# A change to a kernel

A Trainium2 kernel in raw Bass. Each change is traced through the code before it is run; then its result is given, and at the end why.

## The inputs

From the reference program:

~~~python
D_MODEL = 1024
BATCH = 1
SEQ = 256
DEPTH = 2
GRID_W = 64
CTX_LEN = 256
A_HEAD_DIM = 64
A_HEADS = D_MODEL // (2 * A_HEAD_DIM)
A_KV_HEADS = A_HEADS // 4
WINDOW = 128
A_BLOCK = WINDOW
ROPE_BASE = 10000.0
ROPE_AXIS = A_HEAD_DIM // 2
B_DV = 64
B_DK = B_DV // 2
B_HEADS = D_MODEL // (4 * B_DV)
GLA_RANK = 16
GLA_TAU = 16.0
GLA_CHUNK = 16
C_DH = 64
C_HEADS = D_MODEL // (4 * C_DH)
MLSTM_CHUNK = 64
MLSTM_CONV = 3
A_OUT = A_HEADS * A_HEAD_DIM
A_KV = A_KV_HEADS * A_HEAD_DIM
B_KW = B_HEADS * B_DK
B_VW = B_HEADS * B_DV
C_W = C_HEADS * C_DH
MIX_WIDTH = A_OUT + B_VW + C_W
IN_SPLITS = (A_OUT, A_KV, A_KV, B_KW, B_KW, B_VW, B_VW, GLA_RANK, GLA_RANK, C_W, C_W, C_W, 4 * C_HEADS, C_W)
IN_WIDTH = A_OUT + 2 * A_KV + 2 * B_KW + 2 * B_VW + 2 * GLA_RANK + 4 * C_W + 4 * C_HEADS
D_FF = 2816
FFN_RES = 0.5
N_MOD = 9
EPS = 1e-6
kernel_name = 'hybrid_headgroup_diffusion_block'
_drawn_inputs = setup_inputs
def setup_inputs(seed: int = 0) -> dict:
    key = jax.random.key(seed)
    ks = jax.random.split(key, 24)
    def nrm(k, shape, s):
        return jax.random.normal(k, shape, jnp.float32) * s
    n_l = DEPTH
    return {
        'x': nrm(ks[0], (BATCH, SEQ, D_MODEL), 1.0),
        'c': nrm(ks[1], (BATCH, D_MODEL), 1.0),
        'ctx': nrm(ks[2], (BATCH, CTX_LEN, D_MODEL), 1.0),
        'c_ctx': nrm(ks[3], (D_MODEL,), 1.0),
        'ada_w': nrm(ks[4], (n_l, D_MODEL, N_MOD * D_MODEL), D_MODEL ** -0.5),
        'ada_b': nrm(ks[5], (n_l, N_MOD * D_MODEL), 0.02),
        'norm_g': 1.0 + nrm(ks[6], (n_l, 6, D_MODEL), 0.02),
        'ffn1_wg': nrm(ks[7], (n_l, D_MODEL, D_FF), D_MODEL ** -0.5),
        'ffn1_wu': nrm(ks[8], (n_l, D_MODEL, D_FF), D_MODEL ** -0.5),
        'ffn1_wd': nrm(ks[9], (n_l, D_FF, D_MODEL), D_FF ** -0.5),
        'ffn2_wg': nrm(ks[10], (n_l, D_MODEL, D_FF), D_MODEL ** -0.5),
        'ffn2_wu': nrm(ks[11], (n_l, D_MODEL, D_FF), D_MODEL ** -0.5),
        'ffn2_wd': nrm(ks[12], (n_l, D_FF, D_MODEL), D_FF ** -0.5),
        'w_in': nrm(ks[13], (n_l, D_MODEL, IN_WIDTH), D_MODEL ** -0.5),
        'b_in': nrm(ks[14], (n_l, IN_WIDTH), 0.02),
        'w_out': nrm(ks[15], (n_l, MIX_WIDTH, D_MODEL), MIX_WIDTH ** -0.5),
        'attn_sink': nrm(ks[16], (n_l, A_HEADS), 0.5),
        'gla_w_alpha': nrm(ks[17], (n_l, 2, GLA_RANK, B_KW), GLA_RANK ** -0.5),
        'gla_b_alpha': nrm(ks[18], (n_l, 2, B_KW), 0.1),
        'gla_norm': 1.0 + nrm(ks[19], (n_l, B_VW), 0.02),
        'mlstm_conv': nrm(ks[20], (n_l, MLSTM_CONV, 2 * C_W), MLSTM_CONV ** -0.5),
        'mlstm_f_bias': jnp.linspace(3.0, 6.0, C_HEADS, dtype=jnp.float32) + nrm(ks[21], (n_l, 2, C_HEADS), 0.1),
        'mlstm_norm': 1.0 + nrm(ks[22], (n_l, C_W), 0.02),
    }
def setup_inputs(seed=0):
    import zlib
    import numpy as np
    out = dict(_drawn_inputs(seed))
    spreads = {}
    factors = {}
    for name, (base, spread) in spreads.items():
        noise = np.random.default_rng([zlib.crc32(name.encode()), seed]).standard_normal(out[name].shape)
        drawn = base * np.exp(spread * noise) if base else spread * noise
        out[name] = jnp.asarray(drawn.astype(out[name].dtype))
    for name, factor in factors.items():
        out[name] = (out[name] * factor).astype(out[name].dtype)
    return out
~~~

## The kernel

This version passes the check below. Parts that the changes do not touch are left out, as marked.

~~~python
import math
from contextlib import ExitStack
import concourse.bass as bass
from concourse import mybir
ALU = mybir.AluOpType
ACT = mybir.ActivationFunctionType
F32 = mybir.dt.float32
F32R = mybir.dt.float32r
U32 = mybir.dt.uint32
AX_X = mybir.AxisListType.X
P = 128
DM = 1024
KT = DM // P
LAT = 256
CTX = 256
TOK = LAT + CTX
TT = TOK // P
DEPTH = 2
D_FF = 2816
FT = D_FF // P
N_MOD = 9
MOD_TILES = N_MOD * KT
# ... lines 23 to 29 left out
A_HEADS, A_DIM, A_GROUPS = 8, 64, 2
B_HEADS, B_DK, B_DV = 4, 32, 64
C_HEADS, C_DIM = 4, 64
RANK, TAU = 16, 16.0
FFN_RES = 0.5
NEG = -1e30
COL_Q, COL_K, COL_V = 0, 512, 640
# ... lines 37 to 41 left out
             + [COL_MQ, COL_MQ + P, COL_MK, COL_MK + P, COL_MV, COL_MV + P, COL_K, COL_V, COL_GK, COL_GV, COL_GV + P])
T_Q, T_GQ, T_GG, T_OG, T_MQ, T_MV, T_K, T_V, T_GK, T_GV, T_SMALL = 0, 4, 5, 7, 9, 13, 15, 16, 17, 18, 20
# ... lines 44 to 49 stand in the diff
V_GLAN = V_CONV + 12
V_MLN = V_GLAN + 2
V_BA = V_MLN + 2
N_VEC2 = V_BA + 2
LEVELS = [128, 64, 32, 16, 8, 4, 2, 1]
# ... lines 55 to 60 stand in the diff
        BIAS_RUNS.append([_j, _col, 1])
def blocks_before(layer, mods):
# ... lines 63 to 65 left out
COLUMNS_FREE = [FIRST_BLOCKS] + [TURN[z - 1][1] for z in range(1, 3 * DEPTH)]
def weight_units():
# ... lines 68 to 79 stand in the diff
                        mlstm_f_bias, mlstm_norm, k_ident, k_rot, k_swap, k_cos, k_sin, k_band, k_level, k_sel, out):
    units = weight_units()
    with ExitStack() as stack:
        cursor = [(nc.sbuf_base + 63) // 64 * 64]
        def sized(shape, dt):
            return (math.prod(shape[1:]) * 4 + 31) // 32 * 32
# ... lines 86 to 91 left out
        def overlay(start, size, tensors):
            made, offset = [], start
            for name, shape, dt in tensors:
                made.append(place(name, shape, dt, offset))
                offset += sized(shape, dt)
            assert offset <= start + size, (tensors[0][0], offset - start, size)
            return made
        ROWB = KT * TOK * 4
        H = own("H", [P, KT, TOK])
        U_AT, U_SIZE = cursor[0], 2 * ROWB
        cursor[0] += U_SIZE
        HT_AT, HT_SIZE = cursor[0], 2 * FT * TOK * 4
        cursor[0] += HT_SIZE
        raw = [own(f"raw{s}", [P, 2 * KT * P]) for s in range(2)]
        w_hi = [own(f"w_hi{s}", [P, 2 * KT * P], F32R) for s in range(2)]
        w_lo = [own(f"w_lo{s}", [P, 2 * KT * P], F32R) for s in range(2)]
# ... lines 108 to 112 left out
        tmp_b = [own(f"tmp_b{i}", [P, TOK]) for i in range(2)]
        sq_sum = tmp_b[0]
        rstd = own("rstd", [P, TOK])
        ident = own("ident", [P, P])
# ... lines 117 to 127 left out
        (rows_x, rows_c, *rest) = overlay(HT_AT, HT_SIZE, [
            ("rows_x", [P, TT, DM], F32), ("rows_c", [2 * KT, P], F32),
# ... lines 130 to 154 stand in the diff
        gla_x, gla_kq = [gx0, gx1], [gk0, gk1]
        gla_z = gk0
# ... lines 157 to 163 left out
        bank = [stack.enter_context(nc.psum_tensor(f"bank{i}", [P, 512], F32)) for i in range(8)]
        ada_acc = bank[6]
        def sem(name):
            return stack.enter_context(nc.semaphore(name))
        raw_loaded = [sem(f"raw_loaded{s}") for s in range(2)]
        hi_ready = [sem(f"hi_ready{s}") for s in range(2)]
        lo_ready = [sem(f"lo_ready{s}") for s in range(2)]
# ... lines 171 to 176 left out
        (c_loaded, x_loaded, ones_ready, eps_ready, rows_cleared, rows_loaded, c_silu, c_turned, c_ready, x_turned, x_copied,
         rows_turned, vec_ready, out_turned, out_copied, out_stored, mix_cleared, mix_loaded) = (
            sem(n) for n in ("c_loaded", "x_loaded", "ones_ready", "eps_ready", "rows_cleared", "rows_loaded", "c_silu",
                             "c_turned", "c_ready", "x_turned", "x_copied", "rows_turned", "vec_ready",
                             "out_turned", "out_copied", "out_stored", "mix_cleared", "mix_loaded"))
# ... lines 182 to 190 stand in the diff
               "p_ready", "num_done", "hid_step", "ml_ln", "ml_sqrt", "y_tok_ready", "yt_turned", "yt_full", "yt_hi", "yt_ready")
# ... lines 192 to 195 left out
        def wait(eng, semaphore, value):
            if not (isinstance(value, int) and value <= 0):
                eng.wait_ge(semaphore, value)
# ... lines 199 to 209 stand in the diff
            if n >= len(units):
# ... lines 211 to 222 left out
        def products(acc, wh, wl, xh, xl, first, last):
            nc.tensor.matmul(acc, wh, xh, start=first, stop=False)
            nc.tensor.matmul(acc, wh, xl, start=False, stop=False)
            return nc.tensor.matmul(acc, wl, xh, start=False, stop=last)
        def tile_of(buf, at, k):
            return buf[:, at + k * P:at + (k + 1) * P]
        def columns(o):
            return bank[7] if FIRST_BLOCKS <= o and any(a <= o < b for a, b in BESIDE.values()) else bank[3]
        def quarter(o, r):
            n = QUARTERS * (o - FIRST_BLOCKS) + r
# ... lines 233 to 239 stand in the diff
        block = stack.enter_context(nc.Block())
        @block.sync
        def _(sp):
# ... lines 243 to 275 left out
            def tiles(n, src, runs):
                s = n % 2
                sp.wait_ge(lo_ready[s], n // 2)
                for at, col, m in runs:
                    dst = raw[s][:, at // P * P * KT:(at // P + 1) * P * KT].rearrange("p (k c) -> p k c", k=KT)
                    sp.dma_start(dst[:, :, at % P:at % P + m], src[:, :, col:col + m]).then_inc(raw_loaded[s], 16)
            for layer in range(DEPTH):
# ... lines 283 to 294 stand in the diff
                sp.wait_ge(out_copied, 2 * t + 2)
                sp.dma_start(out[0, t * P:(t + 1) * P, :], Y_ffn[:, 2 * t:2 * t + 2, :].rearrange("p a b -> p (a b)"))\
# ... lines 297 to 299 left out
        def _(pool):
# ... lines 301 to 310 left out
            def vectors():
# ... lines 312 to 315 left out
                for la in range(DEPTH):
                    v1, v2, b = rows_v[2 * la], rows_v[2 * la + 1], b_in[la]
                    parts = [(v1[0:MOD_TILES, :], ada_b[la].rearrange("(j p) -> j p", p=P)),
                             (v1[MOD_TILES:MOD_TILES + 6 * KT, :], norm_g[la].rearrange("n (k p) -> (n k) p", p=P)),
                             (v2[T_SMALL:T_SMALL + 1, 0:2 * RANK], b[COL_RANK:COL_RANK + 2 * RANK].rearrange("(a p) -> a p", a=1)),
                             (v2[T_SMALL:T_SMALL + 1, GATE_ROW:GATE_ROW + 4 * C_HEADS],
                              b[COL_GATE:COL_GATE + 4 * C_HEADS].rearrange("(a p) -> a p", a=1)),
                             (v2[V_CONV:V_CONV + 12, :], mlstm_conv[la].rearrange("w (j p) -> (w j) p", p=P)),
# ... lines 324 to 329 stand in the diff
                        pool.dma_start(dst, src).then_inc(rows_loaded, 16)
            def mixer_constants(layer):
                pool.wait_ge(post["ss_done"], 3 * layer + 1)
# ... lines 333 to 340 stand in the diff
                                 (w_alpha[0:RANK, 0, :], gla_w_alpha[layer, 0]),
# ... lines 342 to 393 left out
        def _(act):
# ... lines 395 to 463 left out
            def project(layer, m):
                n0 = first_unit["in", layer]
                for t in range(N_PROJ):
# ... lines 467 to 471 left out
                    nc.scalar.activation(proj[0:rows, t, 0:T], bank[t % 4][0:rows, 0:T], ACT.Identity,
                                         bias=vec2[layer][0:rows, t:t + 1]).then_inc(m["proj_ready"], 1)
            def attention(layer, m, NQ):
# ... lines 475 to 503 stand in the diff
                nc.scalar.activation(z, gla_z[:].rearrange("p a t -> p (a t)"), ACT.Abs).then_inc(m["gla_act"], 1)
                act.wait_ge(m["gla_act"], 1)
                nc.scalar.activation(z, z, ACT.Exp, scale=-1.0).then_inc(m["gla_act"], 1)
                act.wait_ge(m["gla_act"], 2)
                nc.scalar.activation(z, z, ACT.Ln, bias=1.0).then_inc(m["gla_act"], 1)
                def put(lev):
                    dst = gla_pair if lev == 0 else gla_diag
                    for h in range(B_HEADS):
                        act.wait_ge(m["gla_mm"], B_HEADS * lev + h + 1)
                        nc.scalar.activation(dst[:, h, :, :].rearrange("p a b -> p (a b)")[:, 0:T],
                                             bank[(lev % 2) * 4 + h][:, 0:T], ACT.Copy).then_inc(m["gla_put_act"], 1)
# ... lines 515 to 576 left out
            def gates_and_conv(layer, m, T):
# ... lines 578 to 581 left out
                nc.scalar.activation(proj[:, T_GG:T_GG + 2, 0:T], proj[:, T_GG:T_GG + 2, 0:T], ACT.Silu).then_inc(m["qk_ready"], 1)
                nc.scalar.activation(proj[:, T_OG:T_OG + 2, 0:T], proj[:, T_OG:T_OG + 2, 0:T], ACT.Sigmoid).then_inc(m["qk_ready"], 1)
# ... lines 584 to 591 stand in the diff
                    nc.scalar.activation(u_hi[:, f, 0:T], src, ACT.Copy).then_inc(m["yt_hi"], 1)
# ... lines 593 to 642 left out
        def _(dve):
# ... lines 644 to 732 left out
            def modulation(o):
                layer, b = ADA_ORDER[o]
                at = b // 2 * KT + b % 2 * 4
                bias, gain = (vec1[layer][:, w, at:at + 4].unsqueeze(2).to_broadcast([P, 4, 2]) for w in range(2))
# ... lines 737 to 741 left out
                nc.vector.tensor_tensor(this, this, gain, ALU.mult).then_inc(mod_done, 1)
            def attention(layer, m, NQ):
# ... lines 744 to 792 stand in the diff
                    dve.wait_ge(m["rot_done"], b + 1)
# ... lines 794 to 803 left out
            def gla(layer, m, T):
# ... lines 805 to 820 left out
                nc.vector.tensor_scalar(proj[:, T_GQ, 0:T], proj[:, T_GQ, 0:T], B_DK ** -0.5, None, ALU.mult).then_inc(m["gla_q"], 1)
                dve.wait_ge(m["gla_cum_ready"], 4)
                nc.vector.tensor_scalar(bt_col[:, 0:1], gla_cum[:, 0, TOK - 1:TOK], 1.0 / TAU, None, ALU.mult).then_inc(m["gla_bt"], 1)
                nc.vector.tensor_scalar(bt_col[:, 1:2], gla_cum[:, 1, LAT:LAT + 1], 1.0 / TAU, None, ALU.mult).then_inc(m["gla_bt"], 1)
# ... lines 825 to 836 left out
                def put(lev):
                    for h in range(B_HEADS):
                        dve.wait_ge(m["gla_mm"], B_HEADS * lev + h + 1)
                        dve.wait_ge(m["gla_put_act"], B_HEADS + h + 1)
                        wait(dve, m["gla_put"], B_HEADS * (lev - 3) + h + 1)
                        nt = T // P
                        nc.vector.copy_predicated(gla_diag[:, h, 0:nt, :],
                                                  level_mask[:, lev - 2, :].bitcast(U32).unsqueeze(1).to_broadcast([P, nt, P]),
                                                  bank[(lev % 2) * 4 + h][:, 0:T].rearrange("p (a b) -> p a b", b=P))\
                            .then_inc(m["gla_put"], 1)
# ... lines 847 to 864 left out
                for cols, tile in ((slice(0, LAT), T_GQ), (slice(LAT, TOK), T_GK)):
                    nc.vector.tensor_tensor(kq[:, :, cols], gla_x[0][:, :, cols],
                                            proj[:, tile, cols].unsqueeze(1).to_broadcast([P, 2, LAT]), ALU.mult)\
# ... lines 868 to 874 stand in the diff
                    if ready is not None:
# ... lines 876 to 914 left out
            def mlstm(layer, m, T):
# ... lines 916 to 927 left out
                def scans(out_t, in_t, op0, base):
                    for part in range(2):
                        for d in range(2):
# ... lines 931 to 938 left out
                            if op0 == ALU.mult:
                                ins = nc.vector.tensor_tensor_scan(o, one, x, first, ALU.mult, ALU.add)
                            else:
                                ins = nc.vector.tensor_tensor_scan(o, x, x, first, ALU.max, ALU.max)
# ... lines 943 to 946 left out
                dve.wait_ge(m["gate_row"], 10)
# ... lines 948 to 954 stand in the diff
                    dve.wait_ge(m["num_done"], x + 1)
# ... lines 956 to 973 left out
                for x in range(2 * C_HEADS):
# ... lines 975 to 990 left out
                    nc.vector.scalar_tensor_tensor(W[:, 2, :, :], bank[b0 + 1][:].rearrange("p (s t) -> p s t", s=2),
                                                   C_DIM ** -0.5, W[:, 2, :, :], ALU.mult, ALU.mult).then_inc(m["p_ready"], 1)
                    if x >= 1:
# ... lines 994 to 1008 stand in the diff
                    gate = T_GG + f - 4
                    nc.vector.scalar_tensor_tensor(tmp_b[f % 2][:, 0:T], bank[f][:, 0:T], vec2[layer][:, gain:gain + 1],
                                                   proj[:, gate, 0:T], ALU.mult, ALU.mult).then_inc(m["yt_full"], 1)
# ... lines 1012 to 1047 left out
        def _(pe):
# ... lines 1049 to 1162 left out
            def project_out(layer, m, z, T):
                n0 = first_unit["out", layer]
                pe.wait_ge(m["yt_ready"], KT)
                for u in range(KT // 2):
                    s = begin(n0 + u)
# ... lines 1168 to 1174 stand in the diff
            def attention(layer, m, NQ):
                pe.wait_ge(m["proj_ready"], N_PROJ)
# ... lines 1177 to 1180 left out
                def mlstm_values(g, b):
                    for tt in range(2 * g, 2 * g + 2):
                        for v in range(2):
                            at = (tt % 2 * 2 + v) * P
# ... lines 1185 to 1234 stand in the diff
                    if 1 <= i <= N:
# ... lines 1236 to 1241 stand in the diff
                for lev in range(len(LEVELS) + 1):
# ... lines 1243 to 1282 left out
            def mlstm(layer, m, T):
# ... lines 1284 to 1323 left out
                for x in range(2 * C_HEADS):
# ... lines 1325 to 1329 left out
                    nc.tensor.matmul(bank[6][:], ident[0:64, row:row + 1].to_broadcast([64, P]), g_max[:], start=True, stop=True)                        .then_inc(m["g_done"], 1)
                    if x >= 1:
                        numerators(x - 1)
# ... lines 1333 to 1341 stand in the diff
            nc.tensor.transpose(bank[0][:, 0:2 * KT], rows_c[:], ident[0:2 * KT, 0:2 * KT]).then_inc(c_turned, 1)
            pe.wait_ge(x_loaded, 32)
            pe.wait_ge(c_ready, 1)
            for k in range(KT):
                wait(pe, x_copied, k - 3)
                for tt in range(TT):
                    last = nc.tensor.transpose(bank[k % 4][:, tt * P:(tt + 1) * P], rows_x[:, tt, k * P:(k + 1) * P], ident[:])
# ... lines 1349 to 1355 stand in the diff
                    nc.tensor.transpose(bank[4][:, at:at + P], rows_v[2 * la + v][:], ident[:]).then_inc(rows_turned, 1)
# ... lines 1357 to 1391 left out
    ident = np.eye(P, dtype=np.float32)
    rot = np.zeros((P, P), np.float32)
    swap = np.zeros((P, P), np.float32)
# ... lines 1395 to 1408 left out
    band = np.stack([np.where(j <= i, 0.0, NEG), np.where(j >= i, 0.0, NEG)]).astype(np.float32)
# ... lines 1410 to 1417 left out
def kernel(**inputs):
# ... lines 1419 to 1428 left out
    for name, a in arrays.items():
        args.append(nc.dram_tensor(name, a.shape, _mybir.dt.from_np(a.dtype), kind="ExternalInput").ap())
    for i, (shape, dtype) in enumerate(_OUTS):
        dt = _mybir.dt.from_np(_np.dtype(dtype))
        args.append(nc.dram_tensor(f"out_{i}_dram", shape, dt, kind="ExternalOutput").ap())
# ... lines 1434 to 1437 left out
~~~

## The check

Each version is built for the chip and then run in the instruction-level simulator with its race detector on. The run must end, and the outputs must be finite and agree with the reference within bounds. A version can fail by a data race, a semaphore race, a deadlock, NaN or inf, wrong values, a read of memory that it has not written, or a refusal by the build. The simulator fills memory that was never written with NaN and refuses most reads of bytes that still belong to an earlier tile.

## Change 1, to the kernel above

~~~diff
--- before.py
+++ after.py
@@ -44,6 +44,8 @@
 LAT_ONLY = 10
 N_PROJ = 21
 V_TILES = [T_V, T_GV, T_GV + 1]
+Q_TILES = A_HEADS // A_GROUPS
+MIX_LOADS = 13
 GATE_ROW = 32
 V_ADA, V_NORM = 0, MOD_TILES
 V_BIN, V_CONV = 0, N_PROJ
@@ -55,6 +57,8 @@
 MASKED = LEVELS[2:]
 BIAS_RUNS = []
 for _j, _col in enumerate(TILE_COLS):
+    if _j < T_GQ:
+        continue
     if BIAS_RUNS and BIAS_RUNS[-1][1] + P * BIAS_RUNS[-1][2] == _col:
         BIAS_RUNS[-1][2] += 1
     else:
@@ -68,12 +72,13 @@
     units = []
     for layer in range(DEPTH):
         for q in range(2):
-            units += [(f"gu{q}", layer, 2 * KT * P)] * FT
-            units += [(f"dn{q}", layer, FT // 2 * P)] * (2 * KT)
+            units += [(f"gu{q}", layer, 2 * KT * P, 2)] * FT
+            units += [(f"dn{q}", layer, FT // 2 * P, 2)] * (2 * KT)
             if q == 0:
-                units += [("in", layer, 2 * KT * P)] * (N_PROJ // 2)
-                units += [("small", layer, KT * P)]
-                units += [("out", layer, 2 * KT * P)] * (KT // 2)
+                units += [("in", layer, 2 * KT * P, 4)] * (Q_TILES // 2)
+                units += [("in", layer, 2 * KT * P, 2)] * (N_PROJ // 2 - Q_TILES // 2)
+                units += [("small", layer, KT * P, 2)]
+                units += [("out", layer, 2 * KT * P, 3)] * (KT // 2)
     return units
 def hybrid_block_kernel(nc, x, c, ctx_in, c_ctx, ada_w, ada_b, norm_g, ffn1_wg, ffn1_wu, ffn1_wd, ffn2_wg, ffn2_wu,
                         ffn2_wd, w_in, b_in, w_out, attn_sink, gla_w_alpha, gla_b_alpha, gla_norm, mlstm_conv,
@@ -130,25 +135,29 @@
             *((f"rows_v{i}", [P, P], F32) for i in range(2 * DEPTH)),
             *((f"ada_first{g}", [P, KT, BLOCK], F32) for g in range(FIRST_BLOCKS))])
         rows_v, ada_first = rest[:2 * DEPTH], rest[2 * DEPTH:]
-        (proj, v_tok, vm_tok, y_tok, rot, swap, cos, sin, band, level_mask, w_alpha, sink, gate_sel, f_bias,
+        (proj, v_tok, vm_tok, y_tok, y_att, rot, cos, sin, band, level_mask, w_alpha, sink, gate_sel, f_bias,
          gla_cross) = overlay(HT_AT, HT_SIZE, [
              ("proj", [P, N_PROJ, TOK], F32), ("v_tok", [P, TT, 3 * P], F32),
-             ("vm_tok", [P, TT, C_HEADS, C_DIM + 1], F32), ("y_tok", [P, TT, DM], F32), ("rot", [P, P], F32),
-             ("swap", [P, P], F32), ("cos", [P, LAT], F32), ("sin", [P, LAT], F32), ("band", [P, 2, P], F32),
+             ("vm_tok", [P, TT, C_HEADS, C_DIM + 1], F32), ("y_tok", [P, TT, DM // 2], F32),
+             ("y_att", [P, Q_TILES, TOK], F32), ("rot", [P, P], F32), ("cos", [P, LAT], F32), ("sin", [P, LAT], F32), ("band", [P, 2, P], F32),
              ("level_mask", [P, len(MASKED) + 1, P], F32), ("w_alpha", [2 * RANK, 2, P], F32),
              ("sink", [P, A_HEADS], F32), ("gate_sel", [GATE_ROW + 4 * C_HEADS, 2, 64], F32),
              ("f_bias", [64, 1], F32), ("gla_cross", [P, B_HEADS, 2, LAT], F32)])
+        CROSS_AT = HT_AT + sum(sized(t, F32) for t in (
+            [P, N_PROJ, TOK], [P, TT, 3 * P], [P, TT, C_HEADS, C_DIM + 1], [P, TT, DM // 2], [P, Q_TILES, TOK], [P, P],
+            [P, LAT], [P, LAT], [P, 2, P], [P, len(MASKED) + 1, P], [P, 2, P], [P, A_HEADS], [P, 2, 64], [P, 1]))
+        (att_mask,) = overlay(CROSS_AT, ROWB // 2, [("att_mask", [P, 2, TOK], F32)])
         (gla_pair,) = overlay(HT_AT, HT_SIZE, [("gla_pair", [P, B_HEADS, TT, P], F32)])
         hid, hid_tmp = overlay(HT_AT, HT_SIZE, [("hid", [P, TT, C_HEADS, C_DIM], F32), ("hid_tmp", [P, TT, C_DIM], F32)])
         (qk_conv,) = overlay(ADA_AT, ROWB // 2, [("qk_conv", [P, 4, TOK], F32)])
         n_att = A_HEADS * TT
         (rope_tmp,) = overlay(U_AT, U_SIZE, [("rope_tmp", [P, 5, LAT], F32)])
-        (k_swapped, prob0, prob1, prob2, pt0, pt1, row_max, neg_max, row_sum, sink_exp, neg_sink) = overlay(
-            U_AT, U_SIZE, [("k_swapped", [P, TOK], F32), *((f"probs{i}", [P, TOK], F32) for i in range(3)),
-                           *((f"probs_t{i}", [P, 4, P], F32) for i in range(2)),
+        (prob0, prob1, pt0, pt1, den_inv, row_max, neg_max, row_sum, sink_exp, neg_sink) = overlay(
+            U_AT, U_SIZE, [*((f"probs{i}", [P, A_GROUPS, TOK], F32) for i in range(2)),
+                           *((f"probs_t{i}", [P, A_GROUPS, TOK], F32) for i in range(2)), ("den_inv", [P, TOK], F32),
                            *((n, [P, n_att], F32) for n in ("row_max", "neg_max", "row_sum", "sink_exp")),
                            ("neg_sink", [P, A_HEADS], F32)])
-        probs, probs_t = [prob0, prob1, prob2], [pt0, pt1]
+        probs, probs_t = [prob0, prob1], [pt0, pt1]
         (gla_cum, gx0, gx1, gk0, gk1, gla_diag, bt_col) = overlay(U_AT, U_SIZE, [
             *((n, [P, 2, TOK], F32) for n in ("gla_cum", "gla_x0", "gla_x1", "gla_kq0", "gla_kq1")),
             ("gla_diag", [P, B_HEADS, TT, P], F32), ("bt_col", [P, 2], F32)])
@@ -182,9 +191,9 @@
         NORM = ("sq_ready", "sq_used", "rms_ready", "rstd_ready", "scaled", "moded", "uhi_ready", "u_ready")
         GATED = ("silu_ready", "prod_ready", "hthi_ready", "ht_ready")
         POST = ("y_ready", "ysq_ready", "ysq_added", "ss_done", "ss_rms", "ss_rstd", "y_scaled", "h_added")
-        MIX = ("proj_ready", "v_turned", "v_ready", "vm_ready", "rot_done", "rope_step", "swap_done",
-               "swap_ready", "score", "max_step", "exp_done", "turned", "pt_ready", "pv_done", "o_ready", "sink_step",
-               "sink_done", "gla_z_mm", "gla_z_ready", "gla_act", "gla_la", "gla_cum_ready", "gla_bt", "gla_q",
+        MIX = ("proj_ready", "v_turned", "v_ready", "vm_ready", "rot_done", "rope_step", "score", "max_step",
+               "exp_done", "turned", "pt_act", "pt_dve", "pv_done", "sink_step", "sink_sum", "sink_done", "den_step",
+               "den_turned", "den_ready", "att_ready", "gla_z_mm", "gla_z_ready", "gla_act", "gla_la", "gla_cum_ready", "gla_bt", "gla_q",
                "gla_xk", "gla_xq", "gla_ex", "gla_k", "gla_qs", "gla_mm", "gla_put_act", "gla_put", "gla_cx",
                "gla_cqk", "gla_cmm", "gla_cput", "gla_o", "gla_ln", "gla_sqrt", "conv", "qk_ready", "gate_mm",
                "gate_row", "gate_act", "gate_turned", "gate_col", "kq_done", "g_done", "xg_ready", "w_ready",
@@ -199,11 +208,13 @@
         def steps(eng, count, body):
             for i in range(count):
                 body(i)
+        def loads_by(n):
+            return sum(units[o][3] for o in range(n % 2, n + 1, 2))
         def split_hi(act, n, i=0, per=1):
             if n >= len(units):
                 return
             s, k, size = n % 2, n // 2 + per * i, units[n][2]
-            act.wait_ge(raw_loaded[s], 32 * k + 32)
+            act.wait_ge(raw_loaded[s], 16 * loads_by(n + 2 * per * i))
             wait(act, unit_used[s], k)
             nc.scalar.activation(w_hi[s][:, 0:size], raw[s][:, 0:size], ACT.Copy).then_inc(hi_ready[s], 1)
         def split_lo(dve, n, i=0, per=1):
@@ -233,7 +244,7 @@
             return n % 2, n // 2
         ffn_w = {0: (ffn1_wg, ffn1_wu, ffn1_wd), 1: (ffn2_wg, ffn2_wu, ffn2_wd)}
         first_unit = {}
-        for n, (kind, layer, _) in enumerate(units):
+        for n, (kind, layer, _, _) in enumerate(units):
             first_unit.setdefault((kind, layer), n)
         def width(layer, part):
             return LAT if layer == DEPTH - 1 and part > 0 else TOK
@@ -283,12 +294,27 @@
                 gate_up(layer, 0)
                 down(layer, 0)
                 src = w_in[layer].rearrange("(k p) f -> p k f", p=P)
-                for u in range(N_PROJ // 2):
+                q_src = src[:, :, COL_Q:COL_Q + A_HEADS * A_DIM].rearrange("p k (g j d) -> p k g j d", g=A_GROUPS, j=Q_TILES)
+                for u in range(Q_TILES // 2):
+                    s = (first_unit["in", layer] + u) % 2
+                    sp.wait_ge(lo_ready[s], (first_unit["in", layer] + u) // 2)
+                    for w in range(2):
+                        for g in range(A_GROUPS):
+                            dst = raw[s][:, w * DM:(w + 1) * DM].rearrange("p (k g d) -> p k g d", k=KT, g=A_GROUPS)
+                            sp.dma_start(dst[:, :, g, :], q_src[:, :, g, 2 * u + w, :]).then_inc(raw_loaded[s], 16)
+                for u in range(Q_TILES // 2, N_PROJ // 2):
                     tiles(first_unit["in", layer] + u, src, [(0, TILE_COLS[2 * u], P), (P, TILE_COLS[2 * u + 1], P)])
                 tiles(first_unit["small", layer], src, [(0, COL_RANK, 2 * RANK), (GATE_ROW, COL_GATE, 4 * C_HEADS)])
-                src = w_out[layer].rearrange("(k p) f -> p k f", p=P)
+                att_rows = w_out[layer][0:A_HEADS * A_DIM].rearrange("(g j d) f -> g d j f", g=A_GROUPS, j=Q_TILES)
+                other_rows = w_out[layer][A_HEADS * A_DIM:DM].rearrange("(k p) f -> p k f", p=P)
                 for u in range(KT // 2):
-                    tiles(first_unit["out", layer] + u, src, [(0, 2 * u * P, P), (P, (2 * u + 1) * P, P)])
+                    s = (first_unit["out", layer] + u) % 2
+                    sp.wait_ge(lo_ready[s], (first_unit["out", layer] + u) // 2)
+                    dst = raw[s][:].rearrange("p (k c) -> p k c", k=KT)
+                    for g in range(A_GROUPS):
+                        sp.dma_start(dst[g * A_DIM:(g + 1) * A_DIM, 0:Q_TILES, :], att_rows[g][:, :, u * 2 * P:(u + 1) * 2 * P])\
+                            .then_inc(raw_loaded[s], 16)
+                    sp.dma_start(dst[:, Q_TILES:KT, :], other_rows[:, :, u * 2 * P:(u + 1) * 2 * P]).then_inc(raw_loaded[s], 16)
                 gate_up(layer, 1)
                 down(layer, 1)
             for t in range(LAT // P):
@@ -324,6 +350,9 @@
                              (v2[V_GLAN:V_GLAN + 2, :], gla_norm[la].rearrange("(j p) -> j p", p=P)),
                              (v2[V_MLN:V_MLN + 2, :], mlstm_norm[la].rearrange("(j p) -> j p", p=P)),
                              (v2[V_BA:V_BA + 2, :], gla_b_alpha[la])]
+                    for g in range(A_GROUPS):
+                        parts.append((v2[T_Q:T_Q + Q_TILES, g * A_DIM:(g + 1) * A_DIM],
+                                      b[COL_Q + g * Q_TILES * A_DIM:COL_Q + (g + 1) * Q_TILES * A_DIM].rearrange("(j d) -> j d", d=A_DIM)))
                     for j, col, m in BIAS_RUNS:
                         parts.append((v2[j:j + m, :], b[col:col + m * P].rearrange("(a p) -> a p", p=P)))
                     for dst, src in parts:
@@ -333,8 +362,9 @@
                 nc.gpsimd.memset(w_alpha[:], 0.0).then_inc(mix_cleared, 1)
                 nc.gpsimd.memset(f_bias[:], 0.0).then_inc(mix_cleared, 1)
                 nc.gpsimd.memset(vm_tok[:, :, :, C_DIM:C_DIM + 1], 1.0).then_inc(mix_cleared, 1)
-                pool.wait_ge(mix_cleared, 3 * layer + 3)
-                for dst, src in ((rot[:], k_rot), (swap[:], k_swap), (cos[:], k_cos), (sin[:], k_sin),
+                nc.gpsimd.memset(att_mask[:], 0.0).then_inc(mix_cleared, 1)
+                pool.wait_ge(mix_cleared, 4 * layer + 4)
+                for dst, src in ((rot[:], k_rot), (att_mask[:, 0, P:2 * P], k_band[0]), (att_mask[:, 1, 0:P], k_band[1]), (cos[:], k_cos), (sin[:], k_sin),
                                  (band[:], k_band.rearrange("b p k -> p b k")),
                                  (level_mask[:], k_level.rearrange("l p k -> p l k")),
                                  (gate_sel[GATE_ROW:GATE_ROW + 4 * C_HEADS, :, :], k_sel),
@@ -475,29 +505,38 @@
                 for tt in range(TT):
                     act.wait_ge(m["v_turned"], tt + 1)
                     nc.scalar.activation(v_tok[:, tt, :], bank[3 + tt][:, 0:3 * P], ACT.Copy).then_inc(m["v_ready"], 1)
-                act.wait_ge(m["swap_done"], 1)
-                nc.scalar.activation(k_swapped[:], bank[1][:], ACT.Copy).then_inc(m["swap_ready"], 1)
-                N = A_HEADS * NQ
                 def turned(i):
-                    qb = i // A_HEADS
+                    W = TOK if i // Q_TILES < 2 else CTX
+                    act.wait_ge(m["turned"], 2 * i + 1)
+                    wait(act, m["pv_done"], i - 1)
+                    nc.scalar.activation(probs_t[i % 2][:, 0, 0:W], bank[4][:, 0:W], ACT.Copy).then_inc(m["pt_act"], 1)
+                def sink_terms(qb):
+                    act.wait_ge(m["sink_sum"], qb + 1)
+                    at = slice(qb * A_HEADS, (qb + 1) * A_HEADS)
+                    nc.scalar.activation(sink_exp[:, at], sink_exp[:, at], ACT.Exp).then_inc(m["sink_done"], 1)
+                def denominators(qb):
+                    act.wait_ge(m["den_turned"], qb + 1)
+                    wait(act, m["att_ready"], qb)
+                    nc.scalar.activation(den_inv[:], bank[7][:], ACT.Copy).then_inc(m["den_ready"], 1)
+                N = Q_TILES * NQ
+                for i in range(N):
+                    qb = i // Q_TILES
                     W = TOK if qb < 2 else CTX
-                    act.wait_ge(m["turned"], i + 1)
-                    wait(act, m["pv_done"], i - 1)
-                    nc.scalar.activation(probs_t[i % 2][:].rearrange("p a b -> p (a b)")[:, 0:W], bank[4 + i % 2][:, 0:W],
-                                         ACT.Copy).then_inc(m["pt_ready"], 1)
-                for i in range(N):
-                    qb = i // A_HEADS
-                    W = TOK if qb < 2 else CTX
-                    act.wait_ge(m["max_step"], 2 * i + 2)
-                    wait(act, m["turned"], i - 2)
-                    nc.scalar.activation(probs[i % 3][:, 0:W], bank[(i % 2) * 2 + i // 2 % 2][:, 0:W], ACT.Exp,
-                                         bias=neg_max[:, i:i + 1], scale=A_DIM ** -0.5,
-                                         accum_out=row_sum[:, i:i + 1]).then_inc(m["exp_done"], 1)
+                    for g in range(A_GROUPS):
+                        e = 2 * i + g
+                        act.wait_ge(m["max_step"], 3 * i + 3)
+                        scores = probs[i % 2][:, g, 0:W] if qb < 2 else bank[2 * (i % 2) + g][:, 0:W]
+                        nc.scalar.activation(probs[i % 2][:, g, 0:W], scores, ACT.Exp, bias=neg_max[:, e:e + 1],
+                                             scale=A_DIM ** -0.5, accum_out=row_sum[:, e:e + 1]).then_inc(m["exp_done"], 1)
+                    if i % Q_TILES == 0 and qb > 0:
+                        sink_terms(qb - 1)
                     if i >= 1:
                         turned(i - 1)
+                    if i % Q_TILES == 2 and qb > 0:
+                        denominators(qb - 1)
+                sink_terms(NQ - 1)
                 turned(N - 1)
-                act.wait_ge(m["sink_step"], 2)
-                nc.scalar.activation(sink_exp[:, 0:N], sink_exp[:, 0:N], ACT.Exp).then_inc(m["sink_done"], 1)
+                denominators(NQ - 1)
             def gla(layer, m, T):
                 z = gla_x[0][:].rearrange("p a t -> p (a t)")
                 act.wait_ge(m["gla_z_ready"], 2)
@@ -584,8 +623,9 @@
             def turn_y(layer, m, T):
                 for f in range(KT):
                     if f < 4:
-                        act.wait_ge(m["yt_turned"], f + 1)
-                        src = bank[f][:, 0:T]
+                        act.wait_ge(m["att_ready"], T // P)
+                        act.wait_ge(m["y_tok_ready"], 2 * (T // LAT))
+                        src = y_att[:, f, 0:T]
                     else:
                         act.wait_ge(m["yt_full"], f - 3)
                         src = tmp_b[f % 2][:, 0:T]
@@ -744,49 +784,66 @@
                 for g in range(2):
                     dve.wait_ge(m["v_turned"], TT + g + 1)
                     nc.vector.tensor_copy(vm_tok[:, 2 * g:2 * g + 2, :, 0:C_DIM],
-                                          bank[[7, 2][g]][:].rearrange("p (t h d) -> p t h d", t=2, d=C_DIM))\
+                                          bank[7 - g][:].rearrange("p (t h d) -> p t h d", t=2, d=C_DIM))\
                         .then_inc(m["vm_ready"], 1)
                     if g == 0:
                         rope(layer, m)
-                dve.wait_ge(mix_loaded, 16 * 12 * (layer + 1))
+                dve.wait_ge(mix_loaded, 16 * MIX_LOADS * (layer + 1))
                 nc.vector.tensor_scalar(neg_sink[:], sink[:], -1.0, None, ALU.mult).then_inc(m["sink_step"], 1)
                 dve.wait_ge(m["sink_step"], 1)
-                N = A_HEADS * NQ
-                def put(i):
-                    qb, h = i // A_HEADS, i % A_HEADS
-                    dve.wait_ge(m["pv_done"], i + 1)
-                    nc.vector.tensor_copy(y_tok[:, qb, h * A_DIM:(h + 1) * A_DIM], bank[6 + i % 2][:, 0:A_DIM])\
-                        .then_inc(m["o_ready"], 1)
+                N = Q_TILES * NQ
+                def turned(i):
+                    W = TOK if i // Q_TILES < 2 else CTX
+                    dve.wait_ge(m["turned"], 2 * i + 2)
+                    wait(dve, m["pv_done"], i - 1)
+                    nc.vector.tensor_copy(probs_t[i % 2][:, 1, 0:W], bank[5][:, 0:W]).then_inc(m["pt_dve"], 1)
+                def sink_sums(qb):
+                    at = slice(qb * A_HEADS, (qb + 1) * A_HEADS)
+                    nc.vector.tensor_tensor(sink_exp[:, at].rearrange("p (j g) -> p j g", g=A_GROUPS),
+                                            neg_max[:, at].rearrange("p (j g) -> p j g", g=A_GROUPS),
+                                            sink[:].rearrange("p (g j) -> p j g", g=A_GROUPS), ALU.add).then_inc(m["sink_sum"], 1)
+                def inverses(qb):
+                    at = slice(qb * A_HEADS, (qb + 1) * A_HEADS)
+                    dve.wait_ge(m["sink_done"], qb + 1)
+                    nc.vector.tensor_tensor(row_sum[:, at], row_sum[:, at], sink_exp[:, at], ALU.add).then_inc(m["den_step"], 1)
+                    dve.wait_ge(m["den_step"], 2 * qb + 1)
+                    nc.vector.reciprocal(row_sum[:, at], row_sum[:, at]).then_inc(m["den_step"], 1)
+                def outputs(qb):
+                    dve.wait_ge(m["den_ready"], qb + 1)
+                    dve.wait_ge(m["pv_done"], Q_TILES * (qb + 1))
+                    nc.vector.tensor_tensor(y_att[:, :, qb * P:(qb + 1) * P], bank[6][:].rearrange("p (j q) -> p j q", q=P),
+                                            den_inv[:].rearrange("p (j q) -> p j q", q=P), ALU.mult).then_inc(m["att_ready"], 1)
                 for i in range(N):
-                    qb, h = i // A_HEADS, i % A_HEADS
+                    qb, j = i // Q_TILES, i % Q_TILES
                     W = TOK if qb < 2 else CTX
-                    dve.wait_ge(m["score"], i + 1)
-                    nc.vector.tensor_reduce(row_max[:, i:i + 1], bank[(i % 2) * 2 + i // 2 % 2][:, 0:W], AX_X,
-                                            ALU.max).then_inc(m["max_step"], 1)
-                    dve.wait_ge(m["max_step"], 2 * i + 1)
-                    nc.vector.tensor_scalar(neg_max[:, i:i + 1], row_max[:, i:i + 1], -A_DIM ** -0.5, neg_sink[:, h:h + 1],
-                                            ALU.mult, ALU.min).then_inc(m["max_step"], 1)
-                    if i >= 3:
-                        put(i - 3)
-                for i in range(N - 3, N):
-                    put(i)
-                dve.wait_ge(m["max_step"], 2 * N)
-                by_head = neg_max[:, 0:N].rearrange("p (q h) -> p q h", h=A_HEADS)
-                nc.vector.tensor_tensor(sink_exp[:, 0:N].rearrange("p (q h) -> p q h", h=A_HEADS), by_head,
-                                        sink[:].unsqueeze(1).to_broadcast([P, NQ, A_HEADS]), ALU.add).then_inc(m["sink_step"], 1)
-                dve.wait_ge(m["sink_done"], 1)
-                nc.vector.tensor_tensor(row_sum[:, 0:N], row_sum[:, 0:N], sink_exp[:, 0:N], ALU.add).then_inc(m["sink_step"], 1)
-                dve.wait_ge(m["sink_step"], 3)
-                nc.vector.reciprocal(row_sum[:, 0:N], row_sum[:, 0:N]).then_inc(m["sink_step"], 1)
-                dve.wait_ge(m["sink_step"], 4)
-                dve.wait_ge(m["o_ready"], N)
-                for qb in range(NQ):
-                    y = y_tok[:, qb, 0:A_HEADS * A_DIM].rearrange("p (h d) -> p h d", d=A_DIM)
-                    nc.vector.tensor_tensor(y, y, row_sum[:, qb * A_HEADS:(qb + 1) * A_HEADS].unsqueeze(2)
-                                            .to_broadcast([P, A_HEADS, A_DIM]), ALU.mult).then_inc(m["sink_step"], 1)
-                dve.wait_ge(m["sink_step"], 4 + NQ)
+                    for g in range(A_GROUPS):
+                        e = 2 * i + g
+                        b = bank[2 * (i % 2) + g]
+                        dve.wait_ge(m["score"], e + 1)
+                        if qb < 2:
+                            wait(dve, m["turned"], e - 3)
+                            nc.vector.tensor_tensor_reduce(probs[i % 2][:, g, :], b[:], att_mask[:, qb, :], 1.0, NEG, ALU.add,
+                                                           ALU.max, row_max[:, e:e + 1]).then_inc(m["max_step"], 1)
+                        else:
+                            nc.vector.tensor_reduce(row_max[:, e:e + 1], b[:, 0:W], AX_X, ALU.max).then_inc(m["max_step"], 1)
+                    dve.wait_ge(m["max_step"], 3 * i + 2)
+                    nc.vector.scalar_tensor_tensor(neg_max[:, 2 * i:2 * i + 2], row_max[:, 2 * i:2 * i + 2], -A_DIM ** -0.5,
+                                                   neg_sink[:].rearrange("p (g j) -> p j g", g=A_GROUPS)[:, j, :], ALU.mult, ALU.min)\
+                        .then_inc(m["max_step"], 1)
+                    if i >= 1:
+                        turned(i - 1)
+                    if j == 0 and qb > 0:
+                        inverses(qb - 1)
+                    if j == Q_TILES - 1:
+                        dve.wait_ge(m["max_step"], 3 * i + 3)
+                        sink_sums(qb)
+                    if j == 2 and qb > 0:
+                        outputs(qb - 1)
+                turned(N - 1)
+                inverses(NQ - 1)
+                outputs(NQ - 1)
             def rope(layer, m):
-                dve.wait_ge(mix_loaded, 16 * 12 * (layer + 1))
+                dve.wait_ge(mix_loaded, 16 * MIX_LOADS * (layer + 1))
                 pieces = [(0, T_Q, 2), (1, T_Q + 2, 2), (2, T_K, 1)]
                 count = 0
                 for b, t, n in pieces:
@@ -868,7 +925,7 @@
                         .then_inc(m["gla_cqk"], 1)
                 convolution(layer, m, T)
                 head_norm(m, "gla_ln", "gla_sqrt", [bank[g][:].rearrange("p (n d) -> p n d", d=64) for g in range(T // LAT)],
-                          m["gla_o"], 512)
+                          m["gla_o"], 0)
             def head_norm(m, ln, root, sources, ready, at):
                 n = 0
                 for g, src in enumerate(sources):
@@ -948,7 +1005,7 @@
                 scans(g_max, g_i, ALU.max, 10)
                 nc.vector.tensor_tensor(g_b[:], g_b[:], g_max[:], ALU.add).then_inc(m["gate_row"], 1)
                 dve.wait_ge(m["gate_col"], 2)
-                dve.wait_ge(mix_loaded, 16 * 12 * (layer + 1))
+                dve.wait_ge(mix_loaded, 16 * MIX_LOADS * (layer + 1))
                 def heads_done(x):
                     h, d = x // 2, x % 2
                     num = bank[7][:, 0:NQ * (C_DIM + 1)].rearrange("p (t e) -> p t e", e=C_DIM + 1)
@@ -994,15 +1051,15 @@
                         heads_done(x - 1)
                 heads_done(2 * C_HEADS - 1)
                 head_norm(m, "ml_ln", "ml_sqrt",
-                          [hid[:, 2 * g:2 * g + 2, :, :].rearrange("p t h d -> p (t h) d") for g in range(T // LAT)], None, 768)
+                          [hid[:, 2 * g:2 * g + 2, :, :].rearrange("p t h d -> p (t h) d") for g in range(T // LAT)], None, 256)
             def turn_y(layer, m, T):
                 def low(f):
                     dve.wait_ge(m["yt_hi"], f + 1)
-                    src = bank[f][:, 0:T] if f < 4 else tmp_b[f % 2][:, 0:T]
+                    src = y_att[:, f, 0:T] if f < 4 else tmp_b[f % 2][:, 0:T]
                     nc.vector.tensor_tensor(u_lo[:, f, 0:T], src, u_hi[:, f, 0:T].bitcast(F32), ALU.subtract)\
                         .then_inc(m["yt_ready"], 1)
                 for f in range(4, KT):
-                    dve.wait_ge(m["yt_turned"], f + 1)
+                    dve.wait_ge(m["yt_turned"], f - 3)
                     if f >= 6:
                         dve.wait_ge(m["yt_ready"], 4 + f - 6 + 1)
                     gain = V_GLAN + f - 4
@@ -1168,7 +1225,8 @@
                     for t in range(2 * u, 2 * u + 2):
                         wait(pe, post["ysq_ready"], KT * z + t - 1)
                         for k in range(KT):
-                            last = products(bank[4 + t % 2][:, 0:T], tile_of(w_hi[s], t % 2 * DM, k), tile_of(w_lo[s], t % 2 * DM, k),
+                            at = slice(2 * k * P + t % 2 * P, 2 * k * P + t % 2 * P + P)
+                            last = products(bank[4 + t % 2][:, 0:T], w_hi[s][:, at], w_lo[s][:, at],
                                             u_hi[:, k, 0:T], u_lo[:, k, 0:T], k == 0, k == KT - 1)
                     last.then_inc(unit_used[s], 1)
                 sum_squares(z, T)
@@ -1185,50 +1243,56 @@
                             last = nc.tensor.transpose(b[:, at:at + P], proj[:, T_MV + v, tt * P:(tt + 1) * P], ident[:])
                     last.then_inc(m["v_turned"], 1)
                 mlstm_values(0, bank[7])
-                pe.wait_ge(mix_loaded, 16 * 12 * (layer + 1))
+                pe.wait_ge(mix_loaded, 16 * MIX_LOADS * (layer + 1))
                 for b, t, n in ((0, T_Q, 2), (1, T_Q + 2, 2), (2, T_K, 1)):
                     for j in range(n):
                         last = nc.tensor.matmul(bank[b][:, j * LAT:(j + 1) * LAT], rot[:], proj[:, t + j, 0:LAT], start=True, stop=True)
                     last.then_inc(m["rot_done"], 1)
+                pe.wait_ge(m["v_ready"], TT)
+                mlstm_values(1, bank[6])
                 pe.wait_ge(m["rope_step"], 9)
-                nc.tensor.matmul(bank[1][:], swap[:], proj[:, T_K, :], start=True, stop=True).then_inc(m["swap_done"], 1)
-                mlstm_values(1, bank[2])
-                pe.wait_ge(m["v_ready"], TT)
-                pe.wait_ge(m["vm_ready"], 2)
-                pe.wait_ge(m["swap_ready"], 1)
-                N = A_HEADS * NQ
+                N = Q_TILES * NQ
                 def scores(i):
-                    qb, h = i // A_HEADS, i % A_HEADS
-                    r = h % 2 * A_DIM
-                    keys = proj[:, T_K, :] if h // (A_HEADS // A_GROUPS) == h % 2 else k_swapped[:]
-                    b = bank[(i % 2) * 2 + i // 2 % 2]
-                    wait(pe, m["exp_done"], i - 3)
-                    q = proj[r:r + A_DIM, T_Q + h // 2, qb * P:(qb + 1) * P]
-                    if qb < 2:
-                        nc.tensor.matmul(b[:], q, keys[r:r + A_DIM, :], start=True, stop=False)
-                        other = slice((1 - qb) * P, (2 - qb) * P)
-                        ins = nc.tensor.matmul(b[:, other], ident[:], band[:, qb, :], start=False, stop=True)
-                    else:
-                        ins = nc.tensor.matmul(b[:, 0:CTX], q, keys[r:r + A_DIM, LAT:TOK], start=True, stop=True)
-                    ins.then_inc(m["score"], 1)
+                    qb, j = i // Q_TILES, i % Q_TILES
+                    keys = slice(0, TOK) if qb < 2 else slice(LAT, TOK)
+                    W = keys.stop - keys.start
+                    wait(pe, m["exp_done"], 2 * i - 2)
+                    for g in range(A_GROUPS):
+                        r = slice(g * A_DIM, (g + 1) * A_DIM)
+                        nc.tensor.matmul(bank[2 * (i % 2) + g][:, 0:W], proj[r, T_Q + j, qb * P:(qb + 1) * P], proj[r, T_K, keys],
+                                         start=True, stop=True).then_inc(m["score"], 1)
                 def turn(i):
-                    n = 4 if i // A_HEADS < 2 else 2
-                    pe.wait_ge(m["exp_done"], i + 1)
-                    wait(pe, m["pt_ready"], i - 1)
-                    for cc in range(n):
-                        last = nc.tensor.transpose(bank[4 + i % 2][:, cc * P:(cc + 1) * P], probs[i % 3][:, cc * P:(cc + 1) * P], ident[:])
-                    last.then_inc(m["turned"], 1)
+                    n = 4 if i // Q_TILES < 2 else 2
+                    for g in range(A_GROUPS):
+                        pe.wait_ge(m["exp_done"], 2 * i + g + 1)
+                        wait(pe, m["pt_dve"] if g else m["pt_act"], i)
+                        for cc in range(n):
+                            last = nc.tensor.transpose(bank[4 + g][:, cc * P:(cc + 1) * P], probs[i % 2][:, g, cc * P:(cc + 1) * P], ident[:])
+                        last.then_inc(m["turned"], 1)
                 def values(i):
-                    qb, h = i // A_HEADS, i % A_HEADS
+                    qb, j = i // Q_TILES, i % Q_TILES
                     first_tile = 0 if qb < 2 else 2
                     n = TT - first_tile
-                    g = h // (A_HEADS // A_GROUPS)
-                    pe.wait_ge(m["pt_ready"], i + 1)
-                    wait(pe, m["o_ready"], i - 1)
+                    pe.wait_ge(m["pt_act"], i + 1)
+                    pe.wait_ge(m["pt_dve"], i + 1)
+                    if j == 0:
+                        pe.wait_ge(m["vm_ready"], 2)
+                        wait(pe, m["att_ready"], qb)
                     for cc in range(n):
-                        last = nc.tensor.matmul(bank[6 + i % 2][:, 0:A_DIM], probs_t[i % 2][:, cc, :],
-                                                v_tok[:, first_tile + cc, g * A_DIM:(g + 1) * A_DIM], start=(cc == 0), stop=(cc == n - 1))
+                        for g in range(A_GROUPS):
+                            r = slice(g * A_DIM, (g + 1) * A_DIM)
+                            last = nc.tensor.matmul(bank[6][r, j * P:(j + 1) * P], v_tok[:, first_tile + cc, r],
+                                                    probs_t[i % 2][:, g, cc * P:(cc + 1) * P], start=(cc == 0), stop=(cc == n - 1))
                     last.then_inc(m["pv_done"], 1)
+                def denominators(qb):
+                    pe.wait_ge(m["den_step"], 2 * qb + 2)
+                    wait(pe, m["den_ready"], qb)
+                    for j in range(Q_TILES):
+                        for g in range(A_GROUPS):
+                            at = qb * A_HEADS + j * A_GROUPS + g
+                            last = nc.tensor.matmul(bank[7][g * A_DIM:(g + 1) * A_DIM, j * P:(j + 1) * P],
+                                                    row_sum[:, at:at + 1].to_broadcast([P, A_DIM]), ident[:], start=True, stop=True)
+                    last.then_inc(m["den_turned"], 1)
                 for i in range(N + 2):
                     if i < N:
                         scores(i)
@@ -1236,6 +1300,8 @@
                         turn(i - 1)
                     if i >= 2:
                         values(i - 2)
+                        if i % Q_TILES == 1:
+                            denominators(i // Q_TILES - 1)
             def gla(layer, m, T):
                 for d in range(2):
                     nc.tensor.matmul(bank[d][:], w_alpha[:, d, :], proj[0:2 * RANK, T_SMALL, :], start=True, stop=True)                        .then_inc(m["gla_z_mm"], 1)
@@ -1333,9 +1399,10 @@
                 numerators(2 * C_HEADS - 1)
             def turn_y(layer, m, T):
                 pe.wait_ge(m["y_tok_ready"], 2 * (T // LAT))
-                for f in range(KT):
+                for f in range(Q_TILES, KT):
                     for tt in range(T // P):
-                        last = nc.tensor.transpose(bank[f][:, tt * P:(tt + 1) * P], y_tok[:, tt, f * P:(f + 1) * P], ident[:])
+                        last = nc.tensor.transpose(bank[f][:, tt * P:(tt + 1) * P],
+                                                   y_tok[:, tt, (f - Q_TILES) * P:(f - Q_TILES + 1) * P], ident[:])
                     last.then_inc(m["yt_turned"], 1)
             pe.wait_ge(c_loaded, 48)
             pe.wait_ge(c_silu, 1)
@@ -1349,7 +1416,7 @@
                 last.then_inc(x_turned, 1)
             pe.wait_ge(ones_ready, 1)
             norm_in(0, TOK)
-            pe.wait_ge(rows_loaded, 16 * DEPTH * (8 + len(BIAS_RUNS)))
+            pe.wait_ge(rows_loaded, 16 * DEPTH * (8 + A_GROUPS + len(BIAS_RUNS)))
             for la in range(DEPTH):
                 for v in range(2):
                     at = (2 * v + la) * P
~~~

### Trace

1. Hunks in order:
- Constants: `Q_TILES` = 4, `MIX_LOADS` = 13; `BIAS_RUNS` skips tiles below `T_GQ`.
- `weight_units`: a fourth field, DMAs per unit (2, 4, 2, 2, 3).
- Overlays: `y_tok` halved, `y_att` added, `swap` gone, `att_mask` laid over `gla_cross`; U holds two-group `probs`, `probs_t` and `den_inv`.
- `MIX` semaphores renamed; `loads_by` feeds `split_hi`.
- SP: Q columns and attention rows of w_out loaded by group.
- Pool: two bias parts, one memset, mask loads.
- Act, DVE, PE: attention rewritten over i = 4*qb + j, both groups per trip, banks 0-3 scores, 4-5 turns, 6 values, 7 denominators.
- Head norms at 0 and 256; `turn_y` turns only f = 4..7; `project_out` slices by 2*k*P.

2. Space. HT_SIZE = 2*22*512*4 = 90112. The tensors: 43008 + 6144 + 4160 + 8192 + 8192 + 512 + 1024 + 1024 + 1024 + 3584 + 1024 + 32 + 512 + 32 = 78464, then 8192 for `gla_cross`, 86656 in all. It fits by 3456 bytes. The `CROSS_AT` list has the same shapes in the same order, so `att_mask` (4096 bytes) starts on `gla_cross` and stays inside 8192. U: 16384 + 2048 + 512 + 32 = 18976 of 32768.

3. Weight loads. Do the waits match the DMAs? A Q unit issues 2 w times 2 g = 4; an out unit issues 2 + 1 = 3; `tiles` with two runs issues 2. `loads_by(n)` sums the same parity up to n, and SP's `lo_ready[s] >= n // 2` keeps the next unit's DMAs from filling the count. Each wait is met only by its full total.

4. Q layout. `q_src[:, :, g, 2u+w, :]` is [128, 8, 64], from columns g*256 + j*64 + d; the destination is w*1024 + k*128 + g*64 + d. Tile j thus holds head j in rows 0-63 and head 4+j in rows 64-127. Bias rows 0..3 take `b[g*256 + j*64 + d]` at column g*64 + d: the same order. Bias parts: 8 + 2 + runs, as the PE wait says.

5. Out layout. `att_rows[g]` puts row g*256 + j*64 + d at partition g*64 + d, k = j. `raw` is now (k, 256 columns), and `2 * k * P + t % 2 * P` reads it so. `y_att` tile j must have the same rows; `bank[6][r, j * P:...]` gives them.

6. Constants. `swap` goes and two mask DMAs come: 12 - 1 + 2 = 13. Four memsets per layer match `4 * layer + 4`. The mask places band 0 at columns 128-255 for qb 0 and band 1 at 0-127 for qb 1, equal to the removed `other` slice. Memset and DMAs overlap, but Pool waits on `mix_cleared` before the DMAs.

7. Start of attention. Banks 3-6 hold turned v; PE waits `v_ready >= 4` before `mlstm_values(1, bank[6])`, and DVE reads `bank[7 - g]`. The first scores wait `rope_step >= 9`, which orders rope's scratch before DVE's writes to `probs[0]`. Bank 6 is freed by `vm_ready >= 2` in `values(0)`, and bank 7 with it.

8. Are `probs` reused too soon? For qb < 2 DVE waits `turned >= e - 3`; e = 4 needs 1, which is turn(0) g 0. For qb >= 2 Act writes directly, e.g. i = 8, g 1: Act has waited only for turned 13 from turn(6) g 0. However, it waits `max_step >= 27`, and DVE reached that only after its own `turned(6)`, which waited 14. The needed order follows through DVE.

9. Other slots. `scores(i)` waits `exp_done >= 2i - 2`, both exps of i-2. `turn(i)` waits `pt_act`/`pt_dve >= i`, freeing banks 4 and 5. `probs_t[i%2]` writers wait `pv_done >= i - 1`, i.e. values(i-2). `max_step` is 3 per trip: 2 reduces plus one; waits 3i+2 and 3i+3 agree.

10. Bank 6 accumulation: g 0 and g 1 interleave with `start=(cc == 0)`. The Trainium skill's PSUM page says the start flag clears written bits over the bank in the 32-partition quadrants written. Group 0 writes partitions 0-63, group 1 64-127, so neither clears the other; a new j clears bits only after the former j closed, and data stay.

11. Deadlock? At PE i = 5: values(3), then `denominators(0)` waits `den_step >= 2`, from DVE i = 4, which needs `sink_done >= 1` from Act i = 4, which needs `sink_sum >= 1` from DVE i = 3. At PE i = 6: scores(6), turn(5), then values(4) waits `att_ready >= 1`. DVE i = 6 needs score 14, turned 12, then `den_ready >= 1`; Act i = 6 needs turned 11 and den_turned 1. All come before values(4). Last trips, N = 16: i = 17 runs values(15) and denominators(3), needing `den_step` 8 from DVE's `inverses(3)` after `turned(15)`, given by PE i = 16. N = 8 ends likewise at i = 9. It does not close into a cycle.

12. Denominators. neg_max column e = 8*qb + 2*j + g; the sink view "(g j) -> j g" matches. `row_sum` broadcast as lhsT against `ident` gives out[m, q] = row_sum[q], rows by g, columns by j. Is row_sum complete when DVE adds? DVE `turned(i-1)` waits for turns that waited on `exp_done` 8*(qb+1). `den_inv` is rewritten after `att_ready >= qb`; bank 7 after `den_ready >= qb`. `outputs` has one PSUM input, as VectorE allows.

13. The removed tail wait on `sink_step`. Do later writes over U meet readers? `outputs(NQ-1)` waited all `pv_done`, so `probs_t` under `gla_z` is free; `den_inv` and `row_sum` lie under `gla_kq1`, read last by PE before `den_ready` and by DVE's `outputs`, which precedes DVE's gla work on a strict FIFO engine. The first writer of `gla_kq1` is among lines left out. `gla_cross` is likewise written after the mask's reads in the gla stage.

14. `turn_y`. Act waits `att_ready >= T // P` (4 or 2, equal to NQ) and all of `y_tok_ready` before overwriting U with `u_hi`. DVE waits `yt_turned >= f - 3` for PE's four transposes; y_tok offsets 0 and 256 match (f-4)*128. The `low` call order is left out but its counts are unchanged.

15. `tensor_tensor_reduce` with scale 1.0 and initial NEG has fp32 operands in PSUM and SBUF; nothing printed contradicts the positional order. `MIX` has 63 names.

16. No fault found. The riskiest access is Act's write to `probs[i % 2][:, 1]` for qb >= 2, closed by `act.wait_ge(m["max_step"], 3 * i + 3)` behind DVE's `turned(i - 1)`. Residual risk lies in the fused reduce and the left-out lines. The forecast is a pass.

Verdict before the run: it passes the check (chance of passing: 82 in 100).

### Result

The version passed the check. It also gave the right result on a Trainium2 chip.

## Why change 1 passed

A near version failed with a data race:

~~~text
RaceCondition: Single-core race (core 0)
READ(ln_c_140) without proper synchronization with prior op WRITE(u_hi_75) which is Activation instruction #409, but this READ is only synchronized with Activation instructions through #407.
Prior Instruction I-2072 : ACT Activation wait:S[att_ready]>=4 out=[dt.float32r@u_hi_75_set+512:[[4096, 128], [1, 512]]] in=[dt.float32@y_att_95_set+512:[[2048, 128], [1, 512]], 0, 1, 0] func=ActivationFunctionType.Copy  update:S[yt_hi]++1
[cut]
~~~

From that version to this one:

~~~diff
--- before.py
+++ after.py
@@ -625,4 +625,5 @@
                     if f < 4:
                         act.wait_ge(m["att_ready"], T // P)
+                        act.wait_ge(m["y_tok_ready"], 2 * (T // LAT))
                         src = y_att[:, f, 0:T]
                     else:
~~~

The easiest place to break is Act's first writes in `turn_y`. The passing kernel had `act.wait_ge(m["yt_turned"], f + 1)` for f < 4. PE issued those transposes only after `pe.wait_ge(m["y_tok_ready"], 2 * (T // LAT))`, so the wait also held Act behind both head norms. The change takes `src` from `y_att` and drops that chain.

`att_ready >= T // P` shows only that attention's outputs are written. That is long before the gla and mlstm head norms end. The added `act.wait_ge(m["y_tok_ready"], 2 * (T // LAT))`, a value of 4 at T = 512, restores the order directly.

The near version lacks just that line. Its message shows the Activation with `wait:S[att_ready]>=4` writing `u_hi` at +512, which is f = 1, against a read of `ln_c`. That read is synchronized only through Activation #407, while the write is #409. So the two buffers share bytes. The reader is likely the last `head_norm`, as its name and its `ml_ln` semaphore suggest; its body and the placement of `ln_c` are left out.

The deciding rule comes from the message and the code: a semaphore that reports one producer does not release memory still read by another stage. The Trainium skill says the same in general: engines meet only through semaphores.

The trace in hindsight. The forecast was right. Step 14 decided it: "all of `y_tok_ready` before overwriting U with `u_hi`" is the very wait that the near version lacks. It did not name `ln_c` or say that the removed `yt_turned` wait had carried this order, and step 16 ranked a `probs` write as riskier.

One detail of step 16 is false: in trip i DVE raises `max_step` to 3i + 3 before it calls `turned(i - 1)`, so Act's wait for 3i + 3 stands behind `turned(i - 2)`. That is the call needed to free `probs[i % 2]`, as step 8 has it for i = 8, so the conclusion holds. Recounted: 86656 of 90112 bytes, 18976 of 32768, 63 `MIX` names, 13 loads, and waits 27, 14 and 13 at i = 8.

Steps 13, 14 and 15 rested in part on left-out lines or a guess: the first writer of `gla_kq1`, the writing of `gla_cross`, the call order of `low`, and the argument order of `tensor_tensor_reduce`. The simulator pass and the right chip result settle these doubts for the runs made.

To carry over. When a change stops routing tiles through an engine and drops the consumer's wait on it, list what that engine had itself waited for. Check that the new wait still covers every earlier reader of the bytes the consumer overwrites, not only the producer of its source.
